# A change to a kernel

A Trainium2 kernel in raw Bass. Each change is traced through the code before it is run; then its result is given, and at the end why.

## The inputs

From the reference program:

~~~python
D_MODEL = 1024
BATCH = 1
SEQ = 512
DEPTH = 1
CTX_LEN = 256
GRID_W = 64
FOURIER_W = 512
FOURIER_GROUPS = 8
RWKV_W = D_MODEL - FOURIER_W
HEAD = 64
N_HEADS = RWKV_W // HEAD
N_DIR = 2
DECAY_RANK = 64
ICLR_RANK = 64
GATE_RANK = 128
D_FF = 2816
RWKV_PROJ_W = 3 * RWKV_W + N_DIR * DECAY_RANK + N_DIR * ICLR_RANK + GATE_RANK
PROJ_W = FOURIER_W + RWKV_PROJ_W
NORM_EPS = 1e-6
GN_EPS = 64e-5
KK_EPS = 1e-12
N_HEADS_2 = 8
HEAD_DIM = 64
D_ATT = N_HEADS_2 * HEAD_DIM
WIN_ROWS_MAX = 8
WIN_COLS = 16
D_CONV = 512
CONV_WIDTH = 31
N_GROUPS = 4
EXPERTS_PER_GROUP = 8
N_EXPERTS = N_GROUPS * EXPERTS_PER_GROUP
TOP_K_IN_GROUP = 2
D_EXPERT = 512
MOE_BLOCK = 128
NEG_INF = -1e30
Q0 = 0
K0 = Q0 + D_ATT
V0 = K0 + D_ATT
GLU0 = V0 + D_ATT
GA0 = GLU0 + 2 * D_CONV
GB0 = GA0 + D_MODEL
D_IN = GB0 + D_MODEL
_drawn_inputs = setup_inputs
def setup_inputs(seed=0):
    out = dict(first_inputs(seed))
    for name, value in second_inputs(seed + 1).items():
        if name != "x":
            out[name + "_2"] = value
    return out
def setup_inputs(seed=0):
    import zlib
    import numpy as np
    out = dict(_drawn_inputs(seed))
    spreads = {}
    factors = {'ctx': 3.136,
     'c_ctx': 5.579,
     'norm1_g': 2.714,
     'norm2_g': 3.098,
     'decay_w2': 8.0,
     'iclr_a2': 5.759,
     'k_k': 8.0,
     'k_a': 5.389,
     'gn_g': 8.0,
     'gn_b': 8.0,
     'fourier_g': 4.579,
     'ffn_conv_b': 6.745,
     'ctx_2': 3.907,
     'b_mod_2': 6.845,
     'norm_mix_2': 8.0,
     'rpb_2': 8.0,
     'conv_b_2': 8.0,
     'conv_ln_g_2': 8.0,
     'conv_ln_b_2': 8.0,
     'norm_ffn_2': 4.977,
     'b_router_group_2': 8.0,
     'b_router_expert_2': 8.0,
     'final_norm_2': 2.832}
    for name, (base, spread) in spreads.items():
        noise = np.random.default_rng([zlib.crc32(name.encode()), seed]).standard_normal(out[name].shape)
        drawn = base * np.exp(spread * noise) if base else spread * noise
        out[name] = jnp.asarray(drawn.astype(out[name].dtype))
    for name, factor in factors.items():
        out[name] = (out[name] * factor).astype(out[name].dtype)
    return out
~~~

## The kernel

This version passes the check below. Parts that the changes do not touch are left out, as marked.

~~~python
import collections
import itertools
import numpy as np
import concourse.bass as bass
import concourse.mybir as mybir
from concourse.alu_op_type import AluOpType as ALU
ACT = mybir.ActivationFunctionType
F32 = mybir.dt.float32
I32 = mybir.dt.int32
U32 = mybir.dt.uint32
AX = mybir.AxisListType.X
ADD, SUB, MUL, MAX = ALU.add, ALU.subtract, ALU.mult, ALU.max
P = 128
D, KD = 1024, 8
SEQ, CTX = 512, 256
ALL = CTX + SEQ
GRID_W, ROWS = 64, SEQ // 64
# ... lines 18 to 20 left out
N_CTX, N_CHUNK = CTX // CHUNK, ALL // CHUNK
D_FF = 2816
KF = D_FF // P
# ... lines 24 to 35 left out
RING, SLOT = 4, 2048
MOD_FIRST = [0, 4, 1, 5, 2, 6, 3, 7]
FIRST_ORDER = [*range(8, 16), *range(4, 8), 16, 17, 18]
BLOCK, SPAN = 16, 32
WINDOW, BIAS_OF = (0, 8, 24, 32), (0, 1, 1, 2)
def columns(fields):
    at, out = 0, {}
# ... lines 43 to 81 left out
    for t2 in range(2):
# ... lines 83 to 89 left out
        of, at = p[:, None] % BLOCK + (0, 16, 48)[y], np.arange(SPAN)[None] + (0, 8, 32)[y]
# ... lines 91 to 107 left out
    half = SEQ // 2 + 1
# ... lines 109 to 118 left out
    q, row, col = np.arange(P)[:, None, None, None], np.arange(ROWS)[None, None, :, None], np.arange(SPAN)[None, None, None, :]
    first = np.array((0, -8, -16))[None, :, None, None]
# ... lines 121 to 141 left out
    bias = np.concatenate([one["b_router_group_2"][0], one["b_router_expert_2"][0]])
# ... lines 143 to 146 left out
        both = np.stack([one[a][0], one[b]])
# ... lines 148 to 151 left out
    w_up = one["ffn_w_up"][0]
    up = np.stack([w_up[:, :D_FF].reshape(D, KF, P), w_up[:, D_FF:].reshape(D, KF, P)], 2)
# ... lines 154 to 160 left out
        "w_up": tiled(np.ascontiguousarray(up.reshape(D, 2 * D_FF)), 256),
# ... lines 162 to 178 left out
        self.psum = nc.alloc_psum_tensor("psum", [P, 4096], F32)
        self.bank = [self.psum[:, 512 * i:512 * i + 512] for i in range(8)]
        self.vec = self.mem[:, 0:N_COL]
        self.const = self.mem[:, N_COL:N_COL + N_CONST]
        at = N_COL + N_CONST
        self.mod = [self.mem[:, at + 96 * b:at + 96 * b + 96].rearrange("p (m t) -> p m t", t=2) for b in range(2)]
# ... lines 185 to 187 left out
        self.silu = [self.mem[:, at + 16 * b:at + 16 * b + 16] for b in range(2)]
# ... lines 189 to 195 left out
        self.freed = {}
        self.stream = []
        self.place = {}
# ... lines 199 to 201 left out
    def sem(self, name):
        s = self.named.pop(name, None) or self.nc.alloc_semaphore(name)
        self.live.append(s)
        return s
# ... lines 206 to 209 left out
        self.freed = {g: [] for g in self.freed}
    def v(self, name, i=0, n=1):
        return self.vec[:, COL[name] + i:COL[name] + i + n]
    def c(self, name, i=0, n=128):
        return self.const[:, CAT[name] + i:CAT[name] + i + n]
    def at(self, words, n):
        assert self.free_at + words + n <= 53100, (self.free_at + words + n)
        return self.mem[:, self.free_at + words:self.free_at + words + n]
    def slot(self, g, n=SLOT):
        a = self.ring_at + (g % RING) * SLOT
        return self.mem[:, a:a + n]
    def weights_ready(self, pe, g):
        pe.wait_ge(self.w_loaded[g % RING], 16 * (g // RING + 1))
    def put(self, name, tile, use=""):
        self.place[name + use, tile] = len(self.stream)
        self.stream.append(self.d[name][tile])
    def number(self, name, tile):
        return self.place[name, tile]
    def frees(self, numbers, sem, per=1):
        for i, g in enumerate(numbers):
            self.freed[g] = [(sem, per * (i + 1))]
# ... lines 231 to 233 left out
    def send_weights(self, sp, upto=None):
# ... lines 235 to 248 left out
    for kt in range(KD):
# ... lines 250 to 263 left out
        last = pe.matmul(bank[g:g + 32, :], k.c("pick", 31 - j // 4, 32), x, start=j < 4, stop=j >= len(pieces) - 4, skip_group_check=True)
# ... lines 265 to 267 left out
        last = pe.matmul(bank[:, at + 16 * q:at + 16 * q + 8], rows[:, P * q:P * q + P], k.c("by_piece", 0, 8),
                         start=True, stop=True, skip_group_check=True)
    return last
def mod_add_bias(k, dve, bank, at, b, m0, t, n, added, value):
    four = lambda x: x.rearrange("p (j q) -> p j q", q=4)
    mod = k.mod[b][:, :, t]
    sums = bank[:, at:at + 64].rearrange("p (q j) -> p j q", q=4)[:, 0:n]
    bias = k.v(("ada_b", "b_mod")[b], m0, 4 * n)
# ... lines 276 to 286 left out
    def __init__(self, k, name, src, dst, parts, gain, shift, after=None):
        self.src, self.dst, self.parts, self.gain, self.shift, self.after = src, dst, parts, gain, shift, after
        self.done = k.sem(name + "_applied")
# ... lines 290 to 294 left out
        for kt in range(KD):
# ... lines 296 to 298 left out
    def ready(self, pe, kt, i):
        pe.wait_ge(self.done, len(self.parts) * kt + i + 1)
# ... lines 301 to 305 left out
    at = work + KD * ALL
# ... lines 307 to 311 left out
    landed = [k.sem(f"start_x{i}") for i in range(4)]
# ... lines 313 to 319 left out
    mod = k.mod[0]
# ... lines 321 to 341 left out
        for kt in range(KD):
# ... lines 343 to 392 left out
        for kt in range(KD):
# ... lines 394 to 425 left out
                dve.tensor_tensor(halves, halves, spread, MUL).then_inc(s["normal"], 1)
# ... lines 427 to 439 left out
    def __init__(self, k, name, work, stat, spread, tiles=KD, second=None, stat2=None):
# ... lines 441 to 451 left out
        ins = act.activation(halved(out) if len(src.shape) == 3 else out, src, ACT.Square)
# ... lines 453 to 457 left out
        for n, bank in enumerate((self.stat, self.stat2) if self.second else (self.stat,)):
# ... lines 459 to 487 left out
    acc, rows = mod_places
# ... lines 489 to 781 left out
                    dve.tensor_tensor(prods[ct], K[:, 0, ct, CTX:ALL], in_time(1, K[:, 1, ct, CTX:ALL]), ADD).then_inc(s["both"], 1)
# ... lines 783 to 811 left out
        last = eng.tensor_tensor(x[:, 0:j, j:32], x[:, 0:j, j:32], part, ADD).then_inc(step, 1)
# ... lines 813 to 819 left out
    N = ring(0, 4096).rearrange("p (n q c) -> p n q c", n=8, q=8)
# ... lines 821 to 824 left out
    S, tmp_p = pair(work[:, 10240:10752], 8), work[:, 10752:11008]
# ... lines 826 to 848 left out
    both = [(q, h) for q in range(8) for h in range(2)]
# ... lines 850 to 865 left out
    half = lambda i, x: k.psum[:, 512 + 1024 * i:1536 + 1024 * i].rearrange("p (g x t) -> p g x t", g=8, x=2)[:, :, x]
# ... lines 867 to 958 left out
        def lower(c, bank, pieces=both):
# ... lines 960 to 1065 left out
        ready = lambda n: both[2 * 4 * (n % 2) + 2 * (n // 2):2 * 4 * (n % 2) + 2 * (n // 2) + 2]
# ... lines 1067 to 1347 left out
    def __init__(self, k, name, per, tiles_of, rhs, gate, x, dst, banks=(0, 1, 2, 3), norm=None):
        self.k, self.per, self.tiles_of, self.rhs, self.gate, self.x, self.dst = k, per, tiles_of, rhs, gate, x, dst
        self.banks, self.norm = [k.bank[b] for b in banks], norm
        self.summed, self.done = k.sem(name + "_summed"), k.sem(name + "_done")
# ... lines 1352 to 1373 left out
    N, COLS = KF // 2, SEQ // 2
# ... lines 1375 to 1377 left out
        self.k, self.gate, self.x = k, gate, x
        wide = lambda at: k.at(at, n * c).rearrange("p (k t) -> p k t", k=n)
        narrow = lambda at: k.at(at, n * P).rearrange("p (k m) -> p k m", k=n)
        self.b11, self.b12, self.b21, self.b22 = rhs[:, 0:n, 0:c], rhs[:, 0:n, c:2 * c], rhs[:, n:2 * n, 0:c], rhs[:, n:2 * n, c:2 * c]
        self.t1, self.t2, self.t3, self.t4 = wide(t_at), wide(t_at + n * c), self.b12, wide(t4_at)
        self.s1, self.s2, self.s4 = (narrow(s_at + n * P * i) for i in range(3))
        self.p1, self.p2, self.p3, self.p4, self.p5, self.p6, self.p7 = before.p1, before.p2, before.p3, before.p4, before.p5, before.p6, before.p7
        self.s1_made, self.s2_made, self.s3_made, self.s4_made, self.t_made = (
            before.s1_made, before.s2_made, before.s3_made, before.s4_made, before.t_made)
# ... lines 1387 to 1396 left out
    def weights(self, p, i):
        return self.k.slot(self.tile(p, i), self.N * P).rearrange("p (k m) -> p k m", k=self.N)
    def bank(self, b):
        return self.k.bank[b][:, 0:self.COLS]
    def landed(self, eng, p, *tiles):
        for i in tiles:
            self.k.weights_ready(eng, self.tile(p, i))
# ... lines 1404 to 1414 left out
    def make_s3(self, dve, p):
        dve.tensor_tensor(self.weights(p, 2), self.weights(p, 0), self.weights(p, 2), SUB).then_inc(self.s3_made, 1)
# ... lines 1417 to 1422 left out
    def make_t1(self, dve):
        dve.tensor_tensor(self.t1, self.b12, self.b11, SUB).then_inc(self.t_made, 1)
    def make_t2(self, dve):
        dve.wait_ge(self.t_made, self.old + 1)
        dve.tensor_tensor(self.t2, self.b22, self.t1, SUB).then_inc(self.t_made, 1)
    def make_t3(self, dve):
        dve.tensor_tensor(self.t3, self.b22, self.b12, SUB).then_inc(self.t_made, 1)
    def make_t4(self, dve):
        dve.wait_ge(self.t_made, self.old + 3)
        dve.tensor_tensor(self.t4, self.b21, self.t2, SUB).then_inc(self.t_made, 1)
    def product(self, pe, bank, w, rhs, first, last, done):
        for i in range(self.N):
            ins = pe.matmul(self.bank(bank), w[:, i], rhs[:, i], start=first and i == 0, stop=last and i == self.N - 1, skip_group_check=True)
        ins.then_inc(done, 1)
# ... lines 1437 to 1472 left out
    def add(self, dve, p, row, half, bank, done):
        m = 2 * p + row
        x = self.x[:, m, self.COLS * half:self.COLS * half + self.COLS]
        dve.scalar_tensor_tensor(out=x, in0=self.bank(bank), scalar=self.gate(m), in1=x, op0=MUL, op1=ADD).then_inc(done, 1)
# ... lines 1477 to 1510 left out
class SevenSquare:
    N, COLS, PAIRS = KD // 2, SEQ // 2, KD // 2
    def __init__(self, k, name, rhs, gate, x, dst, banks, s_places, t_places, v_kept):
        n, c = self.N, self.COLS
        self.k, self.name, self.gate, self.x, self.dst = k, name, gate, x, dst
        self.X, self.V, self.Z, self.W = banks
        self.b11, self.b12, self.b21, self.b22 = rhs
        self.s1, self.s2, self.s4 = ([s.rearrange("p (k m) -> p k m", k=n) for s in places] for places in s_places)
        self.t1, self.t2, self.t4 = t_places
        self.t3, self.kept, self.v_kept = self.b12, v_kept, k.sem(name + "_v_kept")
        self.p1, self.p2, self.p3, self.p4, self.p5, self.p6, self.p7 = (k.sem(f"seven_product_{i}") for i in range(1, 8))
        self.s1_made, self.s2_made, self.s3_made, self.s4_made, self.t_made = (k.sem("seven_" + x) for x in ("s1", "s2", "s3", "s4", "t"))
# ... lines 1523 to 1529 left out
    def landed(self, eng, p):
        self.k.weights_ready(eng, self.k.number(self.name, p))
    def make_s1(self, dve, p):
        self.landed(dve, p)
        dve.tensor_tensor(self.s1[p], self.quarter(p, 1, 0), self.quarter(p, 1, 1), ADD).then_inc(self.s1_made, 1)
    def make_s2(self, dve, p):
        dve.wait_ge(self.s1_made, p + 1)
        dve.tensor_tensor(self.s2[p], self.s1[p], self.quarter(p, 0, 0), SUB).then_inc(self.s2_made, 1)
    def make_s3(self, dve, p):
        dve.wait_ge(self.s1_made, p + 1)
        dve.tensor_tensor(self.quarter(p, 1, 0), self.quarter(p, 0, 0), self.quarter(p, 1, 0), SUB).then_inc(self.s3_made, 1)
    def make_s4(self, dve, p):
        dve.wait_ge(self.s2_made, p + 1)
        dve.tensor_tensor(self.s4[p], self.quarter(p, 0, 1), self.s2[p], SUB).then_inc(self.s4_made, 1)
    def make_t1(self, dve):
        dve.tensor_tensor(self.t1, self.b12, self.b11, SUB).then_inc(self.t_made, 1)
    def make_t2(self, dve):
        dve.wait_ge(self.t_made, 1)
        dve.tensor_tensor(self.t2, self.b22, self.t1, SUB).then_inc(self.t_made, 1)
    def make_t3(self, dve):
        dve.wait_ge(self.t_made, 1)
        dve.tensor_tensor(self.t3, self.b22, self.b12, SUB).then_inc(self.t_made, 1)
    def make_t4(self, dve):
        dve.wait_ge(self.t_made, 2)
        dve.tensor_tensor(self.t4, self.b21, self.t2, SUB).then_inc(self.t_made, 1)
    def product(self, pe, bank, w, rhs, first, last, done):
        for i in range(self.N):
            ins = pe.matmul(bank, w[:, i], rhs[:, i], start=first and i == 0, stop=last and i == self.N - 1, skip_group_check=True)
        ins.then_inc(done, 1)
    def do_p1(self, pe, p):
        self.landed(pe, p)
        self.product(pe, self.X[p], self.quarter(p, 0, 0), self.b11, True, False, self.p1)
    def do_p5(self, pe, p):
        pe.wait_ge(self.s1_made, p + 1)
        pe.wait_ge(self.t_made, 1)
        self.product(pe, self.V[p], self.s1[p], self.t1, True, True, self.p5)
    def do_p2(self, pe, p):
        if p:
            pe.wait_ge(self.z_added, p)
        self.product(pe, self.Z, self.quarter(p, 0, 1), self.b21, True, True, self.p2)
    def do_p6(self, pe, p):
# ... lines 1571 to 1574 left out
    def do_p3(self, pe, p):
# ... lines 1576 to 1579 left out
    def do_p7(self, pe, p):
# ... lines 1581 to 1584 left out
    def do_p4(self, pe, p):
        pe.wait_ge(self.t_made, 4)
        pe.wait_ge(self.v_added, p + 1)
        self.product(pe, self.X[p], self.quarter(p, 1, 1), self.t4, False, True, self.p4)
    def keep_v(self, act, p):
        act.wait_ge(self.p5, p + 1)
        act.activation(self.kept[:, p], self.V[p], ACT.Copy).then_inc(self.v_kept, 1)
# ... lines 1592 to 1596 left out
    def add(self, dve, p, row, half, new, done):
        dve.scalar_tensor_tensor(out=self.out(p, row, half), in0=new, scalar=self.gate(2 * p + row), in1=self.out(p, row, half),
                                 op0=MUL, op1=ADD).then_inc(done, 1)
# ... lines 1600 to 1613 left out
    def add_v12(self, dve, p):
        dve.wait_ge(self.v_kept, p + 1)
        dve.wait_ge(self.w_added, p + 1)
        self.add(dve, p, 0, 1, self.kept[:, p], self.v12_added)
    def add_v(self, dve, p):
        dve.wait_ge(self.p7, p + 1)
# ... lines 1620 to 1623 left out
    def add_x(self, dve, p):
        dve.wait_ge(self.p4, p + 1)
# ... lines 1626 to 1630 left out
    def pair_added(self, dve, p):
# ... lines 1632 to 1640 left out
        if p + 1 < self.PAIRS:
            self.prepare(dve, p + 1)
            self.make_s3(dve, p + 1)
# ... lines 1644 to 1646 left out
    def square(self, act, norm, m):
        if m % 2 == 0:
            act.wait_ge(self.z_added, m // 2 + 1)
            act.wait_ge(self.v12_added, m // 2 + 1)
        else:
# ... lines 1652 to 1659 stand in the diff
        self.mm, self.rows_done, self.turned, self.added, self.ready = (k.sem("mod2_" + n) for n in ("mm", "rows", "turned", "added", "c32"))
        for g in range(MOD_APART):
            k.freed[k.number("ada2", g)] = [(self.mm, g + 1)]
    def load_apart(self, sp):
        for w, g in zip(self.apart, range(MOD_APART, 8)):
            sp.dma_start(w, self.k.d["ada2"][g]).then_inc(self.apart_landed, 16)
    def rows_by_product(self, pe, g):
# ... lines 1667 to 1675 left out
        if g == 0:
            pe.wait_ge(self.ready, 1)
        for kt in range(KD):
# ... lines 1679 to 1681 left out
        last.then_inc(self.mm, 1)
    def take_rows(self, act, b):
        act.wait_ge(self.mm, 2 * b + 2)
        act.activation(self.rows[:, 512 * b:512 * b + 512], self.k.bank[self.BANKS[b]][:, :], ACT.Copy).then_inc(self.rows_done, 1)
    def turn(self, pe):
        k = self.k
        pe.wait_ge(self.rows_done, 4)
# ... lines 1689 to 1692 left out
    def add(self, dve):
        k = self.k
        mod = k.mod[1]
# ... lines 1696 to 1702 left out
        gain = k.small[:, 24:40].rearrange("p (k t) -> p k t", t=2)
# ... lines 1704 to 1706 left out
class LateMod:
    def __init__(self, k, acc, rows, banks, buffers):
        self.k, self.acc, self.rows, self.sums, self.turned_to = k, acc, rows, *banks
# ... lines 1710 to 1717 left out
    def slot(self, dve, i):
        acc = self.acc[:, 256 * i:256 * i + 256]
# ... lines 1720 to 1732 left out
    def take_rows(self, act):
        act.wait_ge(self.mm, 1)
        act.activation(self.rows, self.sums[:, :], ACT.Copy).then_inc(self.rows_done, 1)
# ... lines 1736 to 1738 left out
    def add(self, dve):
        dve.wait_ge(self.turned, 1)
        mod_add_bias(self.k, dve, self.turned_to, 64, 1, 16, 0, 8, self.added, 0)
# ... lines 1742 to 1871 left out
def w_o_part(k, mix, gate, x, x4, norm, gains, shift, expert_gate, gate_row, w_router, work, r_root, experts):
# ... lines 1873 to 1880 left out
    bias = k.v("router_b", 0, 36)
# ... lines 1882 to 1965 left out
class ContextNorm:
    def __init__(self, k, x, squares, work, bank):
        self.k, self.x, self.squares, self.bank = k, x, squares, bank
        self.root, self.inverse = k.at(work, 64), k.at(work + 64, 64)
        self.landed, self.sq, self.summed, self.rooted, self.inverted, self.spread_done, self.done = (
            k.sem("context_" + n) for n in ("landed", "squared", "summed", "rooted", "inverted", "spread", "normal"))
        self.modulated = k.sem("context_modulated")
    def square(self, act):
        act.wait_ge(self.landed, 16)
# ... lines 1975 to 1984 left out
    def take_root(self, act):
        act.wait_ge(self.summed, 1)
        act.activation(self.root, self.bank[:, 128:192], ACT.Sqrt, bias=self.k.v("eps_norm"), scale=1.0 / D).then_inc(self.rooted, 1)
# ... lines 1988 to 1996 left out
    def normalize(self, dve):
        dve.wait_ge(self.spread_done, 1)
        r = self.bank[:, 256:512].rearrange("p (k t) -> p k t", k=1).broadcast_to([P, KD, CTX])
        dve.tensor_tensor(self.x, self.x, r, MUL).then_inc(self.done, 1)
    def modulate(self, act):
        shift, gain = self.k.mod[1], self.k.small[:, 24:40].rearrange("p (k t) -> p k t", t=2)
# ... lines 2003 to 2065 stand in the diff
            down.do_p6(pe, 0)
            down.do_p7(pe, 0)
            down.do_p4(pe, 0)
            for p in pairs[1:]:
                if p == 1:
                    pe.wait_ge(mod.added, 1)
                down.do_p1(pe, p)
                down.do_p2(pe, p)
# ... lines 2074 to 2084 left out
            pe.wait_ge(context.modulated, KD)
# ... lines 2086 to 2091 left out
            pe.wait_ge(s["inverse1"], 1)
# ... lines 2093 to 2095 left out
            last.then_inc(s["spread2"], 1)
            pe.wait_ge(down.v22_added, down.old + KD // 2)
            proj.context_keys(pe, 2)
            pe.wait_ge(down.x_added, down.old + KD // 2)
            proj.context_keys(pe, 3)
            proj.tensor(pe)
        @block.scalar
# ... lines 2103 to 2126 stand in the diff
                down.square(act, norm, m)
                if m == 3:
                    context.take_root(act)
                if m == 5:
                    act.wait_ge(mod.added, 4)
                    context.modulate(act)
            act.wait_ge(s["total"], 1)
            act.activation(norm.root, total, ACT.Sqrt).then_inc(norm.rooted, 1)
            act.activation(root1, norm.stat[:, 0:P], ACT.Sqrt, bias=k.v("eps_norm"), scale=1.0 / D).then_inc(s["root1"], 1)
# ... lines 2136 to 2174 stand in the diff
            down.add_w(dve, 0)
            down.add_v12(dve, 0)
            mod.add(dve)
            down.add_v(dve, 0)
            down.add_v22(dve, 0)
            down.add_x(dve, 0)
            for p in pairs[1:]:
                down.make_s1(dve, p)
# ... lines 2183 to 2198 left out
            dve.tensor_scalar(total, norm.stat[:, 0:P], 1e-6 / D, 1e-12, MUL, ADD).then_inc(s["both"], 1)
            dve.wait_ge(s["both"], 1)
            dve.scalar_tensor_tensor(out=total, in0=norm.stat2[:, 0:P], scalar=1.0 / D, in1=total, op0=MUL, op1=ADD).then_inc(s["total"], 1)
            norm.invert(dve)
            dve.wait_ge(s["root1"], 1)
            dve.reciprocal(inverse1, root1).then_inc(s["inverse1"], 1)
            dve.wait_ge(norm.spread_done, 1)
            proj.normalize(dve, norm.out)
            dve.wait_ge(s["spread2"], 1)
            proj.vector(dve, k.bank[7])
def block_one(k):
    nc, d = k.nc, k.d
    three = lambda at, n, w: k.at(at, n * w).rearrange("p (n w) -> p n w", n=n)
    four = lambda at, t: k.at(at, 2 * 4 * t).rearrange("p (d c t) -> p d c t", d=2, c=4)
    h, x0 = three(0, KD, ALL), three(6144, KD, ALL)
    m1 = k.mod[0]
# ... lines 2215 to 2258 left out
    x1, h2 = three(30208, KD, SEQ), three(35840, KD, SEQ)
# ... lines 2260 to 2263 left out
    v_kept = left[:, 4:8, 2 * CTX:ALL]
    norm2, gains2 = Norm(k, "norm2", 22528, k.bank[4], k.bank[6]), k.small[:, 16:24]
    mod = SecondMod(k, k.at(25600, 2048), k.at(25088, 256).rearrange("p (k m) -> p k m", k=KD), [k.at(17408 + SLOT * i, SLOT) for i in range(2)])
    quarters_of = mixed_at[:, 0:8:2], mixed_at[:, 1:8:2], gated[:, :, 0:256], gated[:, :, 256:512]
    mixed_out = mix_out_stage(k, Y, bonus_v, gd, g2, gated, mixed, 30208, k.bank[2], quarters_of, lambda m: m1[:, 16 + m, 0:1], x, x_loads, x1, norm2, gains2, mod,
                  s_places, t_places, v_kept)
    hidden = three(0, KF, SEQ)
# ... lines 2271 to 2279 stand in the diff
    for h in range(2):
        b = bias[:, h].rearrange("p (y r c) -> p y r c", y=3, r=ROWS)
        ins = pool.tensor_tensor(b, b, neg, ADD)
    ins.then_inc(done, 1)
class SecondProjection:
    N, COLS = KD // 2, SEQ // 2
    X, Z, V = (4, 5), 0, (1, 2)
    BANKS = (3, 0, 2, 1)
    PAIRS = ([("w_in2_g", g, "u") for g in range(2)] + [("w_in2_g", g, "sig") for g in range(2, 4)] + [("w_in2_q", g, "k") for g in (2, 3)]
# ... lines 2289 to 2292 left out
    def __init__(self, k, x2, context):
        n, c, d = self.N, self.COLS, k.nc.dram_tensor
        three = lambda at, n, w: k.at(at, n * w).rearrange("p (n w) -> p n w", n=n)
# ... lines 2296 to 2311 left out
        self.p1, self.p2, self.p3, self.p4, self.p5, self.p6, self.p7 = (k.sem(f"proj2_product_{i}") for i in range(1, 8))
# ... lines 2313 to 2317 left out
        for p in range(len(self.PAIRS)):
            k.freed[self.tile(p)] = [(self.p4, p + 1), (s["s4"], p + 1)]
# ... lines 2320 to 2322 left out
    def weights(self, p, row, half):
        w = self.k.slot(self.tile(p)).rearrange("p (k m) -> p k m", k=KD)
        return w[:, self.N * half:self.N * half + self.N, P * row:P * row + P]
# ... lines 2326 to 2358 left out
    def make_s3(self, eng, p):
        self.k.weights_ready(eng, self.tile(p))
        a11, a21 = self.weights(p, 0, 0), self.weights(p, 1, 0)
# ... lines 2362 to 2380 left out
    def product(self, pe, bank, w, rhs, first, last, done):
        for i in range(self.N):
            ins = pe.matmul(self.bank(bank), w[:, i], rhs[:, i], start=first and i == 0, stop=last and i == self.N - 1, skip_group_check=True)
        ins.then_inc(done, 1)
    def do_p1(self, pe, p):
        self.k.weights_ready(pe, self.tile(p))
# ... lines 2387 to 2389 left out
    def do_p2(self, pe, p):
# ... lines 2391 to 2395 left out
    def do_p6(self, pe, p):
# ... lines 2397 to 2400 left out
    def do_p5(self, pe, p):
# ... lines 2402 to 2410 left out
    def do_p4(self, pe, p):
        pe.wait_ge(self.s["t"], 4)
        pe.wait_ge(self.s["v_kept"], p + 1)
        self.product(pe, self.X[p % 2], self.weights(p, 1, 1), self.t4, False, True, self.p4)
    def do_p3(self, pe, p):
        pe.wait_ge(self.s["s4"], p + 1)
        pe.wait_ge(self.s["c22"], p + 1)
        self.product(pe, self.V[p % 2], self.s4[p % 2], self.b22, False, True, self.p3)
# ... lines 2419 to 2540 left out
    def add(self, dve, p, row, half, bank, kept, done):
        dve.tensor_tensor(self.place(p, row, half), self.bank(bank), kept, ADD).then_inc(self.s[done], 1)
    def c11(self, dve, p):
        dve.wait_ge(self.s["a_kept"], p + 1)
        dve.wait_ge(self.p2, p + 1)
        self.add(dve, p, 0, 0, self.Z, self.a_kept, "c11")
    def c22(self, dve, p):
        dve.wait_ge(self.s["v_kept"], p + 1)
        dve.wait_ge(self.p5, p + 1)
        self.add(dve, p, 1, 1, self.V[p % 2], self.v_kept, "c22")
    def c12(self, dve, p):
        dve.wait_ge(self.s["u_kept"], p + 1)
        dve.wait_ge(self.p3, p + 1)
        self.add(dve, p, 0, 1, self.V[p % 2], self.u_kept[p % 2], "c12")
# ... lines 2555 to 2625 left out
def attention_stage(k, q, kf, v_ctx, v_win, att, biases, sums, work_p, work_t, reload):
    nc = k.nc
    NB, N = 3, 16
# ... lines 2629 to 3043 left out
class Experts:
    SLOTS = 9
# ... lines 3046 to 3111 left out
def moe_stage(k, out, route, experts, gain, shift, zero, table, gather_rows, y_dram, at_rows, at_work, gate_row, weights, last_token, slot_weight, x_out):
    nc = k.nc
    LAST = N_TURN - 1
# ... lines 3115 to 3244 left out
    with nc.Block("w_o_and_experts") as block:
# ... lines 3246 to 3345 left out
        def _(dve):
# ... lines 3347 to 3364 left out
            def scale(tt):
# ... lines 3366 to 3401 left out
def block_two(k, proj):
    nc, d = k.nc, k.d
    three = lambda at, n, w: k.at(at, n * w).rearrange("p (n w) -> p n w", n=n)
    x = three(0, KD, SEQ)
    m2 = k.mod[1]
    q, kf, v_tok, v_win, ga, gb, conv = proj.q, proj.kf, proj.v_tok, proj.v_win, proj.ga, proj.gb, proj.conv
    biases = [proj.bias0, k.at(9216, 1536).rearrange("p (h w) -> p h w", h=2)]
    att = three(32896, 4, SEQ)
    attention_stage(k, q, kf, v_tok, v_win, att, biases, k.at(5632, 40), k.at(6144, 3072), k.at(39040, 2048),
                    (x, proj.x_dram))
    mix = three(34944, 8, SEQ)
# ... lines 3413 to 3419 stand in the diff
    weights = k.at(4672, 8).rearrange("p (t c) -> p t c", t=4)
    k.over_f, k.over_i = k.at(4680, OVER + 2), k.at(4700, OVER + 2).bitcast(I32)
    h_dram = nc.dram_tensor("h_rows", [SEQ, D], F32, kind="Internal").ap()
    y_dram = nc.dram_tensor("y_rows", [N_PAIR, D], F32, kind="Internal").ap()
    last_token, slot_weight = k.at(4660, 1), k.at(4661, 1)
    gate_row = k.const[:, CAT["scan_l"]:CAT["scan_l"] + D]
    assert CAT["scan_l"] + D <= CAT["before"]
    gather_rows = Gather(k, table, h_dram, 0)
    norm_ffn, gains = Norm(k, "norm_ffn", 39424, k.bank[4], None), k.small[:, 48:56]
    r_root, shift = k.small[:, 56:60], m2[:, 24:32, 0]
# ... lines 3430 to 3484 left out
~~~

## The check

Each version is built for the chip and then run in the instruction-level simulator with its race detector on. The run must end, and the outputs must be finite and agree with the reference within bounds. A version can fail by a data race, a semaphore race, a deadlock, NaN or inf, wrong values, a read of memory that it has not written, or a refusal by the build. The simulator fills memory that was never written with NaN and refuses most reads of bytes that still belong to an earlier tile.

## Change 1, to the kernel above

~~~diff
--- before.py
+++ after.py
@@ -1652,8 +1652,213 @@
             act.wait_ge(self.v22_added, m // 2 + 1)
             act.wait_ge(self.x_added, m // 2 + 1)
         norm.square(act, m, self.dst[:, m])
+class SevenUp:
+    N, COLS, PADS = KD // 2, SEQ // 2, 3
+    OWN = 3
+    OPS = 2 * (9 - OWN)
+    def __init__(self, k, h, hidden, pad_at, s12_at, t_at, kept_at, q_at, part_at, s4_at):
+        n, c = self.N, self.COLS
+        self.k, self.h, self.hidden = k, h, hidden
+        three = lambda at, w: k.at(at, n * w).rearrange("p (k w) -> p k w", k=n)
+        self.b11, self.b12, self.b21, self.b22 = h[:, 0:n, 0:c], h[:, 0:n, c:2 * c], h[:, n:2 * n, 0:c], h[:, n:2 * n, c:2 * c]
+        self.t1, self.t2, self.t3, self.t4 = three(t_at, c), three(t_at + n * c, c), self.b12, three(t_at + 2 * n * c, c)
+        self.s1, self.s2 = ([three(s12_at + n * P * (2 * i + b), P) for b in range(2)] for i in range(2))
+        self.s4 = [three(s4_at + n * P * b, P) for b in range(2)]
+        self.a_keep, self.v_keep, self.u_keep = ([k.at(at + c * b, c) for b in range(2)] for at in kept_at)
+        padw = (ROWS + 2) * (GRID_W + 2)
+        self.pad_flat = k.at(pad_at, self.PADS * 2 * padw).rearrange("p (n r c) -> p n r c", n=2 * self.PADS, r=ROWS + 2)
+        self.pad = k.at(pad_at, self.PADS * 2 * padw).rearrange("p (n h r c) -> p n h r c", n=self.PADS, h=2, r=ROWS + 2)
+        self.q = k.at(q_at, 4 * SEQ).rearrange("p (b h r c) -> p b h r c", b=2, h=2, r=ROWS)
+        self.term = [k.at(at, SEQ).rearrange("p (r c) -> p r c", r=ROWS) for at in part_at]
+        self.p1, self.p2, self.p3, self.p4, self.p5, self.p6, self.p7 = (k.sem(f"up_product_{i}") for i in range(1, 8))
+        self.s1_made, self.s2_made, self.s3_made, self.s4_made, self.t_made = (k.sem("up_" + n) for n in ("s1", "s2", "s3", "s4", "t"))
+        self.a_kept, self.u_kept, self.v_kept = (k.sem("up_" + n + "_kept") for n in "auv")
+        self.c11_done, self.c12_done, self.c21_done, self.c22_done = (k.sem("up_" + n) for n in ("c11", "c12", "c21", "c22"))
+        self.zeroed, self.own, self.joined, self.tap, self.tapped, self.silu, self.made = (
+            k.sem("up_" + n) for n in ("zeroed", "own_taps", "joined", "tap", "tapped", "silu", "hidden"))
+        for m in range(KF):
+            k.freed[k.number("w_up", m)] = [(self.p4, m + 1), (self.s4_made, m + 1)]
+    def weights(self, m, row, half):
+        w = self.k.slot(self.k.number("w_up", m)).rearrange("p (k h m) -> p k h m", k=KD, h=2)
+        return w[:, self.N * half:self.N * half + self.N, row]
+    def landed(self, eng, m):
+        self.k.weights_ready(eng, self.k.number("w_up", m))
+    def x_bank(self, m):
+        return self.k.bank[4][:, self.COLS * (m % 2):self.COLS * (m % 2) + self.COLS]
+    def v_bank(self, m):
+        return self.k.bank[5][:, self.COLS * (m % 2):self.COLS * (m % 2) + self.COLS]
+    def z_bank(self):
+        return self.k.bank[6][:, 0:self.COLS]
+    def acc(self, m, row):
+        return self.k.bank[2 * (m % 2) + row][:, :]
+    def place(self, m, row, half):
+        return self.pad[:, m % self.PADS, row, 1 + 4 * half:5 + 4 * half, 1:GRID_W + 1]
+    def window(self, m, row, i):
+        return self.pad[:, m % self.PADS, row, i // 3:i // 3 + ROWS, i % 3:i % 3 + GRID_W]
+    def tap_weight(self, m, row, i):
+        return self.k.v("ffn_conv_w", i * 2 * KF + m + KF * row)
+    def zero_borders(self, pool):
+        pool.memset(self.pad_flat[:, :, 0:ROWS + 2:ROWS + 1, :], 0.0).then_inc(self.zeroed, 1)
+        pool.memset(self.pad_flat[:, :, 1:ROWS + 1, 0:GRID_W + 2:GRID_W + 1], 0.0).then_inc(self.zeroed, 1)
+    def make_s1(self, pool, m):
+        self.landed(pool, m)
+        if m >= 2:
+            pool.wait_ge(self.p5, m - 1)
+        pool.tensor_tensor(self.s1[m % 2], self.weights(m, 1, 0), self.weights(m, 1, 1), ADD).then_inc(self.s1_made, 1)
+    def make_s2(self, pool, m):
+        pool.wait_ge(self.s1_made, m + 1)
+        if m >= 2:
+            pool.wait_ge(self.p6, m - 1)
+        pool.tensor_tensor(self.s2[m % 2], self.s1[m % 2], self.weights(m, 0, 0), SUB).then_inc(self.s2_made, 1)
+    def make_s3(self, pool, m):
+        a21 = self.weights(m, 1, 0)
+        pool.tensor_tensor(a21, self.weights(m, 0, 0), a21, SUB).then_inc(self.s3_made, 1)
+    def make_s4(self, pool, m):
+        pool.wait_ge(self.s2_made, m + 1)
+        if m >= 2:
+            pool.wait_ge(self.p3, m - 1)
+        pool.tensor_tensor(self.s4[m % 2], self.weights(m, 0, 1), self.s2[m % 2], SUB).then_inc(self.s4_made, 1)
+    def join(self, pool, m, row, i):
+        n = 2 * (i - 1) + 1 - row
+        pool.wait_ge(self.own, 2 * self.OWN * m + self.own_number(row, i))
+        if i > 1:
+            pool.wait_ge(self.joined, 2 * (self.OWN - 1) * m + n - 1)
+        q = self.q[:, m % 2, row]
+        pool.tensor_tensor(q, q, self.term[1 - row], ADD).then_inc(self.joined, 1)
+    def own_number(self, row, i):
+        return 2 * i + 2 - row if i > 1 else 2 * (1 - row) + i + 1
+    def own_tap(self, act, m, row, i):
+        before = self.joined, 2 * (self.OWN - 1) * m + 2 * (i - 2) + 2 - row
+        if i == 0:
+            if row == 1:
+                act.wait_ge(self.c21_done, m + 1)
+                act.wait_ge(self.c22_done, m + 1)
+            else:
+                act.wait_ge(self.c11_done, m + 1)
+                act.wait_ge(self.c12_done, m + 1)
+            if m >= 2:
+                act.wait_ge(self.tapped, 2 * m - 2)
+            act.activation(self.q[:, m % 2, row], self.window(m, row, i), ACT.Identity, bias=self.k.v("ffn_conv_b", m + KF * row),
+                           scale=self.tap_weight(m, row, i)).then_inc(self.own, 1)
+        else:
+            if m or i > 1:
+                act.wait_ge(*before)
+            act.activation(self.term[1 - row], self.window(m, row, i), ACT.Copy, scale=self.tap_weight(m, row, i)).then_inc(self.own, 1)
+    def make_t1(self, dve, done):
+        dve.wait_ge(done, self.N)
+        dve.tensor_tensor(self.t1, self.b12, self.b11, SUB).then_inc(self.t_made, 1)
+    def make_t2(self, dve, done):
+        dve.wait_ge(done, KD)
+        dve.wait_ge(self.t_made, 1)
+        dve.tensor_tensor(self.t2, self.b22, self.t1, SUB).then_inc(self.t_made, 1)
+    def make_t3(self, dve):
+        dve.tensor_tensor(self.t3, self.b22, self.b12, SUB).then_inc(self.t_made, 1)
+    def make_t4(self, dve):
+        dve.wait_ge(self.t_made, 3)
+        dve.tensor_tensor(self.t4, self.b21, self.t2, SUB).then_inc(self.t_made, 1)
+    def product(self, pe, bank, w, rhs, first, last, done):
+        for i in range(self.N):
+            ins = pe.matmul(bank, w[:, i], rhs[:, i], start=first and i == 0, stop=last and i == self.N - 1, skip_group_check=True)
+        ins.then_inc(done, 1)
+    def do_p1(self, pe, m):
+        self.landed(pe, m)
+        if m >= 2:
+            pe.wait_ge(self.c21_done, m - 1)
+        self.product(pe, self.x_bank(m), self.weights(m, 0, 0), self.b11, True, False, self.p1)
+    def do_p2(self, pe, m):
+        if m:
+            pe.wait_ge(self.c11_done, m)
+        self.product(pe, self.z_bank(), self.weights(m, 0, 1), self.b21, True, True, self.p2)
+    def do_p3(self, pe, m):
+        pe.wait_ge(self.s4_made, m + 1)
+        pe.wait_ge(self.c22_done, m + 1)
+        self.product(pe, self.v_bank(m), self.s4[m % 2], self.b22, False, True, self.p3)
+    def do_p4(self, pe, m):
+        if m == 0:
+            pe.wait_ge(self.t_made, 4)
+        pe.wait_ge(self.v_kept, m + 1)
+        self.product(pe, self.x_bank(m), self.weights(m, 1, 1), self.t4, False, True, self.p4)
+    def do_p5(self, pe, m):
+        pe.wait_ge(self.s1_made, m + 1)
+        if m == 0:
+            pe.wait_ge(self.t_made, 1)
+        if m >= 2:
+            pe.wait_ge(self.c12_done, m - 1)
+        self.product(pe, self.v_bank(m), self.s1[m % 2], self.t1, True, False, self.p5)
+    def do_p6(self, pe, m):
+        pe.wait_ge(self.s2_made, m + 1)
+        if m == 0:
+            pe.wait_ge(self.t_made, 2)
+        pe.wait_ge(self.a_kept, m + 1)
+        self.product(pe, self.x_bank(m), self.s2[m % 2], self.t2, False, False, self.p6)
+    def do_p7(self, pe, m):
+        pe.wait_ge(self.s3_made, m + 1)
+        if m == 0:
+            pe.wait_ge(self.t_made, 3)
+        pe.wait_ge(self.u_kept, m + 1)
+        self.product(pe, self.x_bank(m), self.weights(m, 1, 0), self.t3, False, False, self.p7)
+    def keep_a(self, act, m):
+        act.wait_ge(self.p1, m + 1)
+        if m >= 2:
+            act.wait_ge(self.c11_done, m - 1)
+        act.activation(self.a_keep[m % 2], self.x_bank(m), ACT.Copy).then_inc(self.a_kept, 1)
+    def keep_u(self, act, m):
+        act.wait_ge(self.p6, m + 1)
+        if m >= 2:
+            act.wait_ge(self.c12_done, m - 1)
+        act.activation(self.u_keep[m % 2], self.x_bank(m), ACT.Copy).then_inc(self.u_kept, 1)
+    def keep_v(self, act, m):
+        act.wait_ge(self.p7, m + 1)
+        if m >= 2:
+            act.wait_ge(self.c22_done, m - 1)
+        act.activation(self.v_keep[m % 2], self.x_bank(m), ACT.Copy).then_inc(self.v_kept, 1)
+    def c21(self, act, m):
+        act.wait_ge(self.p4, m + 1)
+        if m >= self.PADS:
+            act.wait_ge(self.tapped, 2 * (m - self.PADS + 1))
+        act.activation(self.place(m, 1, 0), self.x_bank(m).rearrange("p (r c) -> p r c", r=4), ACT.Copy).then_inc(self.c21_done, 1)
+    def take_silu(self, act, m):
+        act.wait_ge(self.tapped, 2 * m + 1)
+        act.activation(self.hidden[:, m], self.acc(m, 0), ACT.Silu).then_inc(self.silu, 1)
+    def add(self, dve, m, row, half, bank, kept, done):
+        if m >= self.PADS:
+            dve.wait_ge(self.tapped, 2 * (m - self.PADS + 1))
+        four = lambda x: x.rearrange("p (r c) -> p r c", r=4)
+        dve.tensor_tensor(self.place(m, row, half), four(bank), four(kept[m % 2]), ADD).then_inc(done, 1)
+    def c11(self, dve, m):
+        dve.wait_ge(self.p2, m + 1)
+        dve.wait_ge(self.a_kept, m + 1)
+        self.add(dve, m, 0, 0, self.z_bank(), self.a_keep, self.c11_done)
+    def c12(self, dve, m):
+        dve.wait_ge(self.p3, m + 1)
+        dve.wait_ge(self.u_kept, m + 1)
+        self.add(dve, m, 0, 1, self.v_bank(m), self.u_keep, self.c12_done)
+    def c22(self, dve, m):
+        dve.wait_ge(self.p5, m + 1)
+        dve.wait_ge(self.v_kept, m + 1)
+        self.add(dve, m, 1, 1, self.v_bank(m), self.v_keep, self.c22_done)
+    def taps(self, dve, m, first, end):
+        for j in range(first, end):
+            i, row = self.OWN + j // 2, j % 2
+            a = self.acc(m, row).rearrange("p (r c) -> p r c", r=ROWS)
+            if j < 2:
+                if m >= 2:
+                    dve.wait_ge(self.made, m - 1)
+                if row:
+                    dve.wait_ge(self.c21_done, m + 1)
+                dve.wait_ge(self.joined, 2 * (self.OWN - 1) * m + 2 * (self.OWN - 1) - row)
+                base = self.q[:, m % 2, row]
+            else:
+                dve.wait_ge(self.tap, (self.OPS - 2) * m + j - 1)
+                base = a
+            dve.scalar_tensor_tensor(out=a, in0=self.window(m, row, i), scalar=self.tap_weight(m, row, i), in1=base, op0=MUL,
+                                     op1=ADD).then_inc(self.tap if i < 8 else self.tapped, 1)
+    def gate(self, dve, m):
+        dve.wait_ge(self.silu, m + 1)
+        dve.wait_ge(self.tapped, 2 * m + 2)
+        dve.tensor_tensor(self.hidden[:, m], self.acc(m, 1), self.hidden[:, m], MUL).then_inc(self.made, 1)
 class SecondMod:
-    BANKS, TURNED = (5, 7, 2, 3), 1
+    BANKS, TURNED = (5, 7, 4, 5), 1
     def __init__(self, k, rows, c32, apart):
         self.k, self.rows, self.c32, self.apart = k, rows, c32, apart
         self.apart_landed = k.sem("mod2_apart_landed")
@@ -2003,63 +2208,89 @@
         act.wait_ge(self.done, 1)
         for kt in range(KD):
             act.activation(self.x[:, kt], self.x[:, kt], ACT.Identity, bias=shift[:, kt, 1:2], scale=gain[:, kt, 1:2]).then_inc(self.modulated, 1)
-def ffn_stage(k, norm2, x1, gain, shift, h, hidden, work, down_args, mod, norm, context, proj):
+def ffn_stage(k, norm2, x1, gain, shift, h, hidden, up_places, down_args, mod, norm, context, proj):
     nc = k.nc
-    NP = 3
-    PADW = (ROWS + 2) * (GRID_W + 2)
-    pad = k.at(work, NP * 2 * PADW).rearrange("p (n h r c) -> p n h r c", n=NP, h=2, r=ROWS + 2)
-    acc = k.at(work + NP * 2 * PADW, 2 * 2 * SEQ).rearrange("p (n h r c) -> p n h r c", n=2, h=2, r=ROWS)
-    s = {n: k.sem("ffn_" + n) for n in ("normal", "zeroed", "up_mm", "padded", "tap", "tapped", "silu", "hidden", "both", "total",
-                                        "root1", "inverse1", "spread2")}
+    s = {n: k.sem("ffn_" + n) for n in ("normal", "both", "total", "root1", "inverse1", "spread2")}
     apply = Applied(k, "norm2", h, h, [(0, SEQ)], gain, shift, after=s["normal"])
-    k.frees([k.number("w_up", m) for m in range(KF)], s["up_mm"])
+    up = SevenUp(k, h, hidden, *up_places)
     down = SevenDown(k, *down_args)
     pairs = range(KD // 2)
     quarter = k.at(40448, 3 * P)
     total, root1, inverse1 = (quarter[:, P * i:P * i + P] for i in range(3))
-    flat = lambda x: x.rearrange("p r c -> p (r c)")
     with nc.Block("ffn_up") as block:
         @block.sync
         def _(sp):
             k.send_weights(sp, k.number("w_up", 8))
             mod.load_apart(sp)
             k.send_weights(sp, k.number("w_down", 4))
-            sp.wait_ge(s["up_mm"], KF)
+            sp.wait_ge(up.p3, KF)
             sp.dma_start(context.x, k.d["ctx2"]).then_inc(context.landed, 16)
             k.send_weights(sp, k.number("w_in2_v", 1) + 1)
             sp.wait_ge(down.p4, down.old + KD // 2)
             proj.sync(sp)
         @block.gpsimd
         def _(pool):
-            pool.memset(k.at(work, NP * 2 * PADW), 0.0).then_inc(s["zeroed"], 1)
+            for make in (up.make_s1, up.make_s2, up.make_s3, up.make_s4):
+                make(pool, 0)
+            up.zero_borders(pool)
+            for p in range(KF + 1):
+                if p + 1 < KF:
+                    up.make_s1(pool, p + 1)
+                    up.make_s2(pool, p + 1)
+                if p:
+                    up.join(pool, p - 1, 1, 1)
+                if p + 1 < KF:
+                    up.make_s3(pool, p + 1)
+                if p:
+                    up.join(pool, p - 1, 0, 1)
+                if p + 1 < KF:
+                    up.make_s4(pool, p + 1)
+                if p:
+                    up.join(pool, p - 1, 1, 2)
+                    up.join(pool, p - 1, 0, 2)
+            pool.wait_ge(mod.mm, 8)
+            down.make_s1(pool, 0)
+            down.make_s2(pool, 0)
+            down.make_s4(pool, 0)
+            down.make_s3(pool, 0)
             proj.pool(pool)
         @block.tensor
         def _(pe):
             for g in range(2, MOD_EARLY):
                 mod.rows_by_product(pe, g)
+            for kt in range(KD // 2):
+                apply.ready(pe, kt, 0)
+            up.do_p1(pe, 0)
+            apply.ready(pe, KD - 1, 0)
+            up.do_p2(pe, 0)
+            pe.wait_ge(mod.rows_done, 1)
             for m in range(KF):
-                g = k.number("w_up", m)
-                k.weights_ready(pe, g)
-                w = k.slot(g).rearrange("p (k h m) -> p k h m", k=KD, h=2)
-                if m == 2:
-                    pe.wait_ge(mod.rows_done, 1)
-                if m >= 3:
-                    pe.wait_ge(s["padded"], m - 2)
-                for h2 in range(2):
-                    for kt in range(KD):
-                        if m == 0 and h2 == 0:
-                            apply.ready(pe, kt, 0)
-                        last = pe.matmul(k.bank[2 * (m % 3) + h2][:, :], w[:, kt, h2], h[:, kt], start=kt == 0, stop=kt == KD - 1)
-                last.then_inc(s["up_mm"], 1)
-            pe.wait_ge(s["padded"], KF - 2)
+                if m == 0:
+                    up.do_p5(pe, m)
+                    up.do_p6(pe, m)
+                else:
+                    up.do_p6(pe, m)
+                    up.do_p3(pe, m - 1)
+                    up.do_p5(pe, m)
+                up.do_p7(pe, m)
+                if m + 1 < KF:
+                    up.do_p1(pe, m + 1)
+                up.do_p4(pe, m)
+                if m + 1 < KF:
+                    up.do_p2(pe, m + 1)
+            up.do_p3(pe, KF - 1)
             for g in range(MOD_EARLY, 8):
+                if g == 4:
+                    pe.wait_ge(up.c21_done, KF)
+                if g == 6:
+                    pe.wait_ge(up.c12_done, KF)
                 mod.rows_by_product(pe, g)
-            pe.wait_ge(s["hidden"], KF // 2)
+            pe.wait_ge(up.made, KF // 2)
             down.do_p1(pe, 0)
-            pe.wait_ge(s["padded"], KF)
+            pe.wait_ge(up.made, KF - 1)
             mod.turn(pe)
             pe.wait_ge(mod.rows_done, 2)
-            pe.wait_ge(s["hidden"], KF)
+            pe.wait_ge(up.made, KF)
             down.do_p2(pe, 0)
             down.do_p3(pe, 0)
             down.do_p5(pe, 0)
@@ -2103,24 +2334,30 @@
         def _(act):
             apply.apply(act)
             mod.take_rows(act, 0)
-            act.wait_ge(s["zeroed"], 1)
-            for m in range(KF + 1):
-                if m == KF:
-                    mod.take_rows(act, 1)
-                    mod.take_rows(act, 2)
-                    mod.take_rows(act, 3)
-                if m < KF:
-                    act.wait_ge(s["up_mm"], m + 1)
-                    if m >= NP:
-                        act.wait_ge(s["tapped"], 2 * (m - NP + 1))
-                    for h2 in range(2):
-                        ins = act.activation(pad[:, m % NP, h2, 1:ROWS + 1, 1:GRID_W + 1],
-                                             k.bank[2 * (m % 3) + h2][:, :].rearrange("p (r c) -> p r c", r=ROWS), ACT.Copy)
-                    ins.then_inc(s["padded"], 1)
-                if m >= 1:
-                    act.wait_ge(s["tapped"], 2 * m - 1)
-                    g = flat(acc[:, (m - 1) % 2, 0])
-                    act.activation(g, g, ACT.Silu).then_inc(s["silu"], 1)
+            up.keep_a(act, 0)
+            act.wait_ge(up.zeroed, 2)
+            for p in range(KF + 3):
+                if p >= 3:
+                    up.take_silu(act, p - 3)
+                if p < KF:
+                    up.keep_u(act, p)
+                if 1 <= p <= KF:
+                    for i in range(2):
+                        up.own_tap(act, p - 1, 1, i)
+                    for i in range(2):
+                        up.own_tap(act, p - 1, 0, i)
+                    up.own_tap(act, p - 1, 1, 2)
+                if p < KF:
+                    up.keep_v(act, p)
+                if 1 <= p <= KF:
+                    up.own_tap(act, p - 1, 0, 2)
+                if p + 1 < KF:
+                    up.keep_a(act, p + 1)
+                if p < KF:
+                    up.c21(act, p)
+                if p == KF + 1:
+                    for b in range(1, 4):
+                        mod.take_rows(act, b)
             warm_root(k, act)
             context.square(act)
             for m in range(KD):
@@ -2136,39 +2373,34 @@
             proj.scalar(act)
         @block.vector
         def _(dve):
-            def product(m):
-                dve.wait_ge(s["silu"], m + 1)
-                dve.wait_ge(s["tapped"], 2 * m + 2)
-                dve.tensor_tensor(hidden[:, m], flat(acc[:, m % 2, 0]), flat(acc[:, m % 2, 1]), MUL).then_inc(s["hidden"], 1)
             for kt in range(KD):
                 dve.tensor_tensor(h[:, kt], x1[:, kt], norm2.out[:, :], MUL).then_inc(s["normal"], 1)
-            for m in range(KF):
-                dve.wait_ge(s["padded"], m + 1)
-                for i in range(9):
-                    for h2 in range(2):
-                        t = m + KF * h2
-                        a = acc[:, m % 2, h2]
-                        src = pad[:, m % NP, h2, i // 3:i // 3 + ROWS, i % 3:i % 3 + GRID_W]
-                        w = k.v("ffn_conv_w", i * 2 * KF + t)
-                        if i == 0:
-                            ins = dve.tensor_scalar(a, src, w, k.v("ffn_conv_b", t), MUL, ADD)
-                        else:
-                            dve.wait_ge(s["tap"], 16 * m + 2 * i + h2 - 1)
-                            ins = dve.scalar_tensor_tensor(out=a, in0=src, scalar=w, in1=a, op0=MUL, op1=ADD)
-                        ins.then_inc(s["tap" if i < 8 else "tapped"], 1)
-                    if i == 1 and m:
-                        product(m - 1)
-            product(KF - 1)
-            dve.wait_ge(mod.mm, 8)
-            down.make_s1(dve, 0)
-            down.make_s2(dve, 0)
-            down.make_s4(dve, 0)
-            dve.wait_ge(s["hidden"], KF)
+            up.make_t1(dve, apply.done)
+            up.make_t2(dve, apply.done)
+            up.make_t3(dve)
+            up.make_t4(dve)
+            dve.wait_ge(up.zeroed, 2)
+            for p in range(KF + 3):
+                if p < KF:
+                    up.c11(dve, p)
+                if 2 <= p < KF + 2:
+                    up.taps(dve, p - 2, 0, 4)
+                if 1 <= p <= KF:
+                    up.c12(dve, p - 1)
+                if 2 <= p < KF + 2:
+                    up.taps(dve, p - 2, 4, 8)
+                if p >= 3:
+                    up.gate(dve, p - 3)
+                if p < KF:
+                    up.c22(dve, p)
+                if 2 <= p < KF + 2:
+                    up.taps(dve, p - 2, 8, up.OPS)
+            dve.wait_ge(up.made, KF)
+            dve.wait_ge(up.p3, KF)
             down.make_t1(dve)
             down.add_a(dve, 0)
             down.make_t2(dve)
             down.add_z(dve, 0)
-            down.make_s3(dve, 0)
             down.make_t3(dve)
             down.make_t4(dve)
             down.add_u(dve, 0)
@@ -2271,9 +2503,11 @@
     final1 = Norm(k, "final1", 27648, k.bank[4], k.bank[6], second=lambda m: k.v("final_g", m), stat2=k.bank[5])
     context = ContextNorm(k, three(35840, KD, CTX), three(37888, KD, CTX), 34560, k.bank[3])
     proj = SecondProjection(k, x1, context.x)
-    ffn_stage(k, norm2, x1, lambda kt, i: gains2[:, kt:kt + 1], lambda kt, i: m1[:, 24 + kt, 0:1], h2, hidden, 11264,
+    ffn_stage(k, norm2, x1, lambda kt, i: gains2[:, kt:kt + 1], lambda kt, i: m1[:, 24 + kt, 0:1], h2, hidden,
+              (11264, 15224, 21504, (39936, 24576, 35328), 27648, (29696, 40448), 34304),
               (mixed_out, hidden, lambda m: m1[:, 40 + m, 0:1], x1, 11264, 21632, 17408), mod, final1,
               context, proj)
+    k.retire()
     return proj
 def mask_bias(k, pool, bias, done):
     neg = k.c("window_neg", 0, 96).rearrange("p (y r c) -> p y r c", y=3, r=1).broadcast_to([P, 3, ROWS, SPAN])
@@ -3413,7 +3647,6 @@
     x4 = three(6144, KD, SEQ)
     merge_stage(k, att, conv, ga, gb, mix, Norm(k, "layer_norm", 6144, k.bank[4], k.bank[6], tiles=KC), k.at(7424, P))
     k.frees_later([k.number("w_o", g) for g in range(4)], "w_o_summed", 2)
-    k.retire()
     experts = Experts(k, 10240)
     w_router = three(4096, KD, 64)
     table = k.at(4608, 2 * N_COLS).bitcast(I32).rearrange("p (b t) -> p b t", t=2)
~~~

### Trace

1. Hunks in order.
 - New class `SevenUp`: seven-product up projection. Products X in halves of bank 4, V in halves of bank 5, Z in bank 6, convolution sums in banks 0 to 3. Many `up_*` semaphores; pads, s, t, keep, q and term buffers.
 - `SecondMod.BANKS` becomes (5, 7, 4, 5).
 - `ffn_stage`: old pad/acc code goes; gpsimd gets `make_s*`, `join` and down's s-making; tensor gets the seven products; scalar gets keeps and own taps; vector gets t-making, c11/c12/c22, taps, gate.
 - Call site gives new addresses; `k.retire()` moves from `block_two` to the end of `block_one`.

2. Space, from the call. Pad 3*2*10*66 = 3960 words, 11264 to 15224. s1/s2: 4*512 to 17272, below `mod.apart` at 17408. t: 21504 to 24576. v_keep 24576 to 25088, where c32 begins. q 27648 to 29696, terms 29696 to 30208 (x1 begins) and 40448 to 40960. s4 34304 to 35328, u_keep to 35840 (h2 begins), a_keep 39936 to 40448. They do not overlap. t2 lies at 22528, where norm2 works: could it be written before the multiplies that read `norm2.out` (bank 6)? `make_t2` waits `done` for KD, and each apply follows a `normal`, hence the reading multiplies. It closes.

3. Taps and joins. ACT order per m is (1,0),(1,1),(0,0),(0,1),(1,2),(0,2), numbers 1 to 6; `own_number` gives 2, 4, 5, 6 for the joins, matching. Joins (1,1),(0,1),(1,2),(0,2) bring `joined` to 4m+1 to 4m+4. For m=1, `own_tap(1,1)` rewrites term[0] after joined 3, which is join (1,2) of m=0, its last reader. `own_tap(0,1)` waits 4, `(1,2)` waits 5, `(0,2)` waits 6. `taps` waits 4m+4 or 4m+3. Each semaphore has one incrementing engine. It closes.

4. Accumulators. `taps` at m=2 waits `made` 1, gate(0), which is issued in vector trip 3 before taps(2) in trip 4; gate(0) follows silu(0). `tap` counts 10 per m (OPS-2), ten ops with i<8 (i=3 to 7); j=2 waits 10m+1, the op of the same row. It closes.

5. Deadlock, first trips. PE: p1(0), p2(0), p5(0), p6(0) after keep_a(0), p7(0) after keep_u(0), p1(1), p4(0) after keep_v(0), p2(1) after c11(0). ACT: keep_u(0), keep_v(0), keep_a(1), c21(0), in agreement. PE m=1: p6(1) has a_kept 2; p3(0) has c22(0); then c12(0) in vector trip 1. ACT trip 1 needs c12(0) for own_tap(0,0,0): p3(0) waits only for c22(0) and s4(0). Gpsimd trip 1 makes s1(2), s2(2) after p5(0), p6(0), then join. A middle trip: gate(2) in vector trip 5 needs silu(2), first on ACT in trip 5, needing taps(2) of vector trip 4. Last: PE p3(21) after c22(21) in vector trip 21; c12(21) in vector trip 22. No cycle appears.

6. Weights. `make_s3` overwrites a21 after s2, which waited s1_made, so s1 has read it. p7 reads it after s3_made. A slot is freed by p4 m+1 and s4_made m+1; PE's p1, p2, p6, p7 of that m precede p4. Each s pair is rewritten only after p5, p6 or p3 of m-2. It closes.

7. PSUM groups in bank 4. `x_bank(m)` is columns 0:256 or 256:512 of the single 2 KiB bank 4. The chain on it is p1 (`True, False`), p6, p7 (`False, False`), p4 (`False, True`), with a, u and v copied out in between. The loop issues:
 `up.do_p7(pe, m)`, then `up.do_p1(pe, m + 1)`, then `up.do_p4(pe, m)`.
 Does p1(m+1), whose first matmul has start=True, disturb the open chain of m? The Trainium skill's PSUM page says a start matmul clears the written bits of the entire 2 KiB bank on the quadrants written, data untouched, whichever columns it writes; the next matmul without start into the other group overwrites its partial sum, with no error.

8. By hand, m=0: x_bank(0) holds p1+p6+p7 in columns 0:256, bits set. p1(1) writes 256:512 with start; bits of columns 0:256 become clear on all partitions. p4(0) then issues i=0 with start=False: bits clear, so it overwrites; i=1 to 3 add. Column data becomes p4 alone. `c21` copies it: C21 lacks p1+p6+p7. The same for m=1 (p1(2) clears 256:512's bits) through m=20; only m=21 has no following p1. PE matmuls run in program order, so this occurs on every schedule. No line re-adds the kept v: `v_keep` goes only to c22, and c21 is a plain Copy. `skip_group_check=True` leaves the open-group situation unchecked.

9. Bank 5 for comparison: p3(m-1) closes its chain before `up.do_p5(pe, m)` starts the next; p3's own bits are intact. Bank 6: p2 is one start-stop group. So only bank 4 loses sums.

10. Bank sharing between engines. p1(m+1) writes bank 4 while ACT's keep_v(m) reads the other half after p7(m); nothing orders them, as p1(2) waits only c21_done 1. Likewise p5(m+1) beside vector's c12(m) in bank 5. The bytes differ, but the skill's collision rule is by bank and quadrant, so hardware can collide. Whether the simulator's race detector judges by bank or by bytes is not shown, so a race report remains possible ahead of the comparison.

11. Mod. With the g==4 and g==6 guards, bank 4 is reused after c21_done KF and bank 5 after c12_done KF; before p5(0), `rows_done` 1 guards bank 5. take_rows at p == KF+1 comes after c21(21). These close. The retire move depends on left-out lines; nothing printed shows a harm.

12. Weighing. Certain on every schedule: the second row group's first half loses p1+p6+p7 for 21 of 22 tiles, which enters hidden through the taps and the gate; finite but far off. Possible: a bank conflict reported first in bank 4 or 5. The forecast is wrong values, with a race report as the second choice.

Verdict before the run: it gives wrong values (chance of passing: 22 in 100).

### Result

The version failed with a data race.

~~~text
PsumBankConflict: PSUM bank conflict (core 0): Activation READ(psum) and the earlier PE WRITE(psum) both use PSUM bank 4, partitions 0-31, and nothing orders them: the earlier instruction is PE instruction #3112 and engine Activation is only synchronized with PE instructions through #3108.
Prior Instruction I-6775 :  PE Matmult out=[dt.float32@psum_set+2304:[[4096, 128], [1, 256]]] in=[dt.float32@mem_set+49235:[[53100, 128], [1, 256]], dt.float32@mem_set+6387:[[53100, 128], [1, 128]]] start_tensor_calc=False stop_tensor_calc=False tile_size=(128, 128) tile_position=(0, 0)  update:S[up_product_1]++1
Current Instruction I-9073 : ACT Activation wait:S[up_product_7]>=1 out=[dt.float32@mem_set+36435:[[53100, 128], [1, 256]]] in=[dt.float32@psum_set+2048:[[4096, 128], [1, 256]], 0, 1, 0] func=ActivationFunctionType.Copy  update:S[up_v_kept]++1
~~~

## Trying a fix

Step 10 found it. PE is `up.do_p1(pe, 1)`, columns 256 on of bank 4 (2304 = 2048 + 256); Activation is `keep_v(0)`, ordered only through `p7`, #3108. The patch also closes bank 5, named there, and steps 7 and 8's lost sums.

~~~diff
--- before.py
+++ after.py
@@ -1763,6 +1763,6 @@
     def do_p1(self, pe, m):
         self.landed(pe, m)
-        if m >= 2:
-            pe.wait_ge(self.c21_done, m - 1)
+        if m:
+            pe.wait_ge(self.c21_done, m)
         self.product(pe, self.x_bank(m), self.weights(m, 0, 0), self.b11, True, False, self.p1)
     def do_p2(self, pe, m):
@@ -1783,6 +1783,6 @@
         if m == 0:
             pe.wait_ge(self.t_made, 1)
-        if m >= 2:
-            pe.wait_ge(self.c12_done, m - 1)
+        if m:
+            pe.wait_ge(self.c12_done, m)
         self.product(pe, self.v_bank(m), self.s1[m % 2], self.t1, True, False, self.p5)
     def do_p6(self, pe, m):
@@ -2274,8 +2274,7 @@
                     up.do_p5(pe, m)
                 up.do_p7(pe, m)
+                up.do_p4(pe, m)
                 if m + 1 < KF:
                     up.do_p1(pe, m + 1)
-                up.do_p4(pe, m)
-                if m + 1 < KF:
                     up.do_p2(pe, m + 1)
             up.do_p3(pe, KF - 1)
@@ -2352,8 +2351,8 @@
                 if 1 <= p <= KF:
                     up.own_tap(act, p - 1, 0, 2)
+                if p < KF:
+                    up.c21(act, p)
                 if p + 1 < KF:
                     up.keep_a(act, p + 1)
-                if p < KF:
-                    up.c21(act, p)
                 if p == KF + 1:
                     for b in range(1, 4):
~~~

Each bank 4 chain now ends, and `c21` reads it, before the next start matmul. `p5(m)` likewise follows `c12(m - 1)`. The new waits risk a deadlock: `keep_a(p + 1)` must follow `c21(p)`, hence the swap, and `c12(m - 1)` needs only `p3(m - 1)` and taps of tile m - 2, whose joins precede. Left-out lines of `SevenDown`, now fed by gpsimd, may still hide a second fault. A pass is more likely than not. Chance of passing: 80 in 100.

The patched version passed the check.

The run confirms that the reported order was missing and that no second fault stops the check; it was not run on a chip. The patch cures bank 4's conflict and lost sums. It gives up the overlap of p1(m+1) with tile m's last copies, and that of p5(m+1) with `c12(m)`; the halves now only alternate. The forecast's "needs only" is false: `c12` also waits for `u_kept` and stands behind `c11(dve, p)`. The bank 5 wait was not tested alone.

## Why change 1 failed

The deciding rule comes from the message and the Trainium skill's PSUM page: a conflict is judged by bank and 32-partition quadrant, not by bytes. Before the change each tile had two whole banks, `2 * (m % 3) + h2`, and `pe.wait_ge(s["padded"], m - 2)` held PE until they had been copied out.

A chip would be harmed whenever the two overlap: the page measured PE writes against ScalarE reads, disjoint columns included, as errors with wrong data.

The trace in hindsight. Step 10 named the reported pair and then left it open: "Whether the simulator's race detector judges by bank or by bytes is not shown". Step 12 ranked it as only "possible". The check lists a data race among the ways to fail, and the missing order is fixed by the waits, not by timing. It therefore deserved first place.

Step 10 missed that keep_a(m+1) reads bank 4 while p4(m), which waits `v_kept` but not `a_kept` for tile m+1, may write its other half, and that c21(m) reads bank 4 while p6(m+1), which waits `a_kept` but not `c21_done`, may write the other half. The patched version closes both: p4(m) and `c21(m)` now come before p1(m+1), and so before `keep_a(m+1)` and p6(m+1).

Step 8's lost sums follow from the PSUM page's rule on start matmuls, yet the first run stopped earlier and no run showed them alone.

To carry over. When a change packs two in-flight matmul groups into halves of one PSUM bank, check every other engine's read or write of that bank against the later matmuls that no wait holds back until it is done, and treat an unordered pair in the same 32-partition quadrant as a conflict even where the columns differ. Check also whether the second group's start matmul falls inside the first group's open chain.
